# A change to a kernel

A Trainium2 kernel in raw Bass. Each change is traced through the code before it is run; then its result is given, and at the end why.

## The inputs

From the reference program:

~~~python
D_MODEL = 1024
BATCH = 1
SEQ = 2048
DEPTH = 1
CHUNK = 64
HEAD_DIM = 64
N_HEADS_A = 8
KV_A = 2
GROUP_A = N_HEADS_A // KV_A
WINDOW = 128
WINDOW_CHUNKS = WINDOW // CHUNK
N_HEADS_B = 8
Q_BLOCK = 128
WIDTH_A = N_HEADS_A * HEAD_DIM
WIDTH_B = N_HEADS_B * HEAD_DIM
MIX_WIDTH = WIDTH_A + WIDTH_B
D_FF = ((8 * D_MODEL + 3 * 256 - 1) // (3 * 256)) * 256
SPLITS = (WIDTH_A, KV_A * HEAD_DIM, KV_A * HEAD_DIM, WIDTH_B, WIDTH_B, WIDTH_B, N_HEADS_B)
IN_COLS = sum(SPLITS)
EPS = 1e-6
ATTN_SCALE = HEAD_DIM ** -0.5
NEG_INF = -1e30
kernel_name = 'hybrid_swa_sink_fox_adaln_block'
_drawn_inputs = setup_inputs
def setup_inputs(seed: int = 0) -> dict:
    key = jax.random.key(seed)
    ks = jax.random.split(key, 16)
    nrm = jax.random.normal
    D = D_MODEL
    return {
        'x': nrm(ks[0], (BATCH, SEQ, D), jnp.float32),
        'c': nrm(ks[1], (BATCH, D), jnp.float32),
        'w_ada': nrm(ks[2], (DEPTH, D, 6 * D), jnp.float32) * D ** -0.5,
        'b_ada': 0.02 * nrm(ks[3], (DEPTH, 6 * D), jnp.float32),
        'g_norm_mix': 1.0 + 0.02 * nrm(ks[4], (DEPTH, D), jnp.float32),
        'w_in': nrm(ks[5], (DEPTH, D, IN_COLS), jnp.float32) * D ** -0.5,
        'b_forget': jax.random.uniform(ks[6], (DEPTH, N_HEADS_B), jnp.float32, 1.0, 4.0),
        'sinks': 0.5 * nrm(ks[7], (DEPTH, N_HEADS_A), jnp.float32),
        'g_grp_a': 1.0 + 0.02 * nrm(ks[8], (DEPTH, WIDTH_A), jnp.float32),
        'g_grp_b': 1.0 + 0.02 * nrm(ks[9], (DEPTH, WIDTH_B), jnp.float32),
        'w_out': nrm(ks[10], (DEPTH, MIX_WIDTH, D), jnp.float32) * MIX_WIDTH ** -0.5,
        'g_norm_ffn': 1.0 + 0.02 * nrm(ks[11], (DEPTH, D), jnp.float32),
        'w_gate_up': nrm(ks[12], (DEPTH, D, 2 * D_FF), jnp.float32) * D ** -0.5,
        'w_down': nrm(ks[13], (DEPTH, D_FF, D), jnp.float32) * D_FF ** -0.5,
        'g_final': 1.0 + 0.02 * nrm(ks[14], (D,), jnp.float32),
    }
def setup_inputs(seed=0):
    import zlib
    import numpy as np
    out = dict(_drawn_inputs(seed))
    spreads = {}
    factors = {'g_norm_mix': 4.794,
     'sinks': 8.0,
     'g_grp_a': 7.115,
     'g_grp_b': 7.728,
     'g_norm_ffn': 4.846,
     'g_final': 2.917}
    for name, (base, spread) in spreads.items():
        noise = np.random.default_rng([zlib.crc32(name.encode()), seed]).standard_normal(out[name].shape)
        drawn = base * np.exp(spread * noise) if base else spread * noise
        out[name] = __import__('jax').numpy.asarray(drawn.astype(out[name].dtype))
    for name, factor in factors.items():
        out[name] = (out[name] * factor).astype(out[name].dtype)
    return out
~~~

## The kernel

This version passes the check below. Parts that the changes do not touch are left out, as marked.

~~~python
from contextlib import ExitStack
import concourse.bass as bass
from concourse import mybir
from concourse.alu_op_type import AluOpType as ALU
F32 = mybir.dt.float32
F32R = mybir.dt.float32r
ACT = mybir.ActivationFunctionType
AXX = mybir.AxisListType.X
P = 128
D = 1024
S = 2048
HD = 64
HA, KVA, HB = 8, 2, 8
GA = HA // KVA
# ... lines 15 to 17 left out
START = 128
SCALE = HD ** -0.5
INV_SCALE = 8.0
NEG = -1e30
DT = D // P
RT = S // P
RG = 512
NRG = S // RG
TPG = RG // P
# ... lines 27 to 33 left out
V_BADA, V_GMIX, V_GFFN, V_GFIN, V_GGRP = 0, 48, 56, 64, 72
V_ROWS = 80
class Core:
# ... lines 37 to 40 left out
        self.cols = self.sbuf("cols", [P, V_ROWS])
# ... lines 42 to 46 left out
    def banks(self, name, n, stack):
        return [stack.enter_context(self.nc.psum_tensor(f"{name}{i}", [P, RG], F32)) for i in range(n)]
# ... lines 49 to 57 left out
def start_counts(k):
    with k.nc.Block() as block:
        @block.gpsimd
        def _(pool):
            for sem in k.stage_sems:
                pool.sem_inc(sem, START)
def wait_apart(eng, passed, sem, value):
    eng.wait_ge(sem, value)
    eng.sem_inc(passed, 1)
def f32(ap):
    return ap.bitcast(F32)
def stage_modulation(k, c, w_ada, vectors, ident_in, ones_in):
    nc = k.nc
    CH, SL = 12, 4
    with ExitStack() as st:
# ... lines 73 to 89 left out
        with nc.Block() as block:
            @block.sync
            def _(sp):
# ... lines 93 to 98 left out
                with sp.Fori(0, CH // SL) as i:
                    for s in range(SL):
                        sp.wait_ge(prod[s], START + i)
                        sp.dma_start(w[s][:, :, :], w_view[:, :, bass.ds((i * SL + s) * RG, RG)]).then_inc(w_in[s], 16)
# ... lines 103 to 126 left out
            def _(dve):
# ... lines 128 to 130 left out
                nc.vector.tensor_copy(k.cols[:, :], small[0][:, 0:V_ROWS]).then_inc(table_used, 1)
                with dve.Fori(0, CH // SL) as i:
                    for s in range(SL):
                        dve.wait_ge(prod[s], START + i + 1)
                        nc.vector.tensor_copy(row[0:1, bass.ds((i * SL + s) * RG, RG)], acc[s][0:1, :]).then_inc(row_ready[s], 1)
                dve.wait_ge(mod_t, START + 1)
                dve.wait_ge(table_used, START + 1)
                nc.vector.tensor_add(k.mod[:, :], small[1][:, 0:48], k.cols[:, V_BADA:V_BADA + 48]).then_inc(mod_ready, 1)
                dve.wait_ge(mod_ready, START + 1)
                for a, g, j in ((k.a_mix, V_GMIX, 1), (k.a_ffn, V_GFFN, 4)):
                    nc.vector.scalar_tensor_tensor(a[:, :], k.mod[:, DT * j:DT * (j + 1)], 1.0, k.cols[:, g:g + DT],
                                                   ALU.add, ALU.mult).then_inc(mod_ready, 1)
def stage_input_norm(k, x, eps, h_hi, h_lo, stack):
    nc = k.nc
    NS = 2 * TPG
    with ExitStack() as st:
# ... lines 147 to 153 left out
        x_in = k.sems("n_x_in", NS)
# ... lines 155 to 158 left out
        with nc.Block() as block:
            @block.sync
            def _(sp):
                with sp.Fori(0, NRG // 2) as i:
                    for s in range(NS):
                        sp.wait_ge(tr_done, START + i * 2 * DT)
                        sp.dma_start(xs[s][:, :], x_rows[bass.ds(i * NS + s, 1), :, :].rearrange("o p d -> p (o d)"))\
                          .then_inc(x_in[s], 16)
            @block.scalar
            def _(act):
                with act.Fori(0, NRG // 2) as i:
                    for r in range(2):
                        for s in range(r * TPG, (r + 1) * TPG):
                            act.wait_ge(x_in[s], START + (i + 1) * 16)
# ... lines 173 to 181 left out
                        for t in range(DT):
# ... lines 183 to 185 left out
                            nc.scalar.activation(h[n % 2][:, :], tr[n % 4][:, :], ACT.Identity,
                                                 bias=k.mod[:, t:t + 1], scale=k.a_mix[:, t:t + 1]).then_inc(h_ready, 1)
# ... lines 188 to 222 left out
def stage_projection(k, w_in, b_forget, h_hi, h_lo, proj, nf_dram):
    nc = k.nc
    with ExitStack() as st:
# ... lines 226 to 242 left out
        with nc.Block() as block:
            @block.sync
            def _(sp):
                with nc.allow_non_contiguous_dma(reason="eight columns of forget gates"):
# ... lines 247 to 253 left out
            def _(pe):
                pe.wait_ge(f_split, START + 2)
                for r in range(NRG):
                    for t in range(DT):
                        a = slice(r * RG, (r + 1) * RG)
# ... lines 259 to 261 left out
                with pe.Fori(0, PT // 2) as i:
                    for s in range(2):
# ... lines 264 to 267 left out
                        for r in range(NRG):
                            a = slice(r * RG, (r + 1) * RG)
# ... lines 270 to 274 left out
            def _(act):
                act.wait_ge(f_in, START + 32)
                for r in range(NRG):
                    act.wait_ge(f_acc, START + r + 1)
                    nc.scalar.activation(logit[:, r * RG:(r + 1) * RG], acc[1][r][0:HB, :], ACT.Identity,
                                         bias=b_f[:, 0:1]).then_inc(f_chain, 1)
# ... lines 281 to 283 left out
                nc.scalar.activation(soft, soft, ACT.Exp, scale=-1.0).then_inc(f_chain, 1)
                act.wait_ge(f_chain, START + NRG + 2)
                nc.scalar.activation(soft, soft, ACT.Ln, bias=1.0).then_inc(f_chain, 1)
# ... lines 287 to 289 left out
                with act.Fori(0, PT // 2) as i:
                    for s in range(2):
                        act.wait_ge(saved[s], START + i * 16)
                        for r in range(NRG):
                            act.wait_ge(done[s], START + i * NRG + r + 1)
                            nc.scalar.activation(out[s][:, r * RG:(r + 1) * RG], acc[s][r][:, :], ACT.Copy)\
# ... lines 296 to 301 left out
            def _(dve):
# ... lines 303 to 313 left out
                split(0, 0)
                split(0, 1)
                dve.wait_ge(f_chain, START + NRG + 3)
                nc.vector.scalar_tensor_tensor(soft, logit, 0.0, soft, ALU.min, ALU.subtract).then_inc(f_dve, 1)
                dve.wait_ge(f_dve, START + 2)
                nc.vector.tensor_tensor_scan(logit, one[:, :], soft, 0.0, ALU.mult, ALU.add).then_inc(f_dve, 1)
                dve.wait_ge(f_dve, START + 3)
                nc.vector.tensor_scalar(logit, logit, -INV_SCALE, None, ALU.mult).then_inc(f_dve, 1)
                with dve.Fori(1, PT // 2) as i:
                    for s in range(2):
                        split(i, s)
def stage_attention_b(k, proj, nf_dram, mask_in, y):
    nc = k.nc
    NP = HB // 2
    units = [(hh, g) for hh in range(2) for g in (3, 2, 1, 0)]
    NU, UH = len(units), len(units) // 2
    n_tiles = [TPG * (g + 1) for _, g in units]
# ... lines 331 to 336 stand in the diff
        v_in = k.sbuf("bv_in", [HD, S], stack=st)
        q_st = [k.sbuf(f"bq{s}", [P, S], F32R, stack=st) for s in range(2)]
        k_hi = [k.sbuf(f"bk_hi{s}", [P, S], F32R, stack=st) for s in range(2)]
        k_lo = [k.sbuf(f"bk_lo{s}", [P, S], F32R, stack=st) for s in range(2)]
        v_st = [k.sbuf(f"bv{s}", [P, RT, P], F32R, stack=st) for s in range(2)]
        nf = [k.sbuf(f"b_nf{s}", [P, S], stack=st) for s in range(2)]
        pf = [k.sbuf(f"b_pf{s}", [P, RT], stack=st) for s in range(2)]
        bias = [k.sbuf(f"b_bias{s}", [P, S], stack=st) for s in range(2)]
        mask = k.sbuf("b_mask", [P, P], stack=st)
        prob = [[k.sbuf(f"b_p{s}_{t}", [P, S], stack=st) for t in range(TPG)] for s in range(2)]
        mx = k.sbuf("b_mx", [P, TPG], stack=st)
        m8 = k.sbuf("b_m8", [P, 2], stack=st)
        neg_m = k.sbuf("b_neg_m", [P, 2], stack=st)
        den = k.sbuf("b_den", [P, 2, TPG], stack=st)
        rden = k.sbuf("b_rden", [P, TPG], stack=st)
        pt_hi = [k.sbuf(f"b_pt_hi{s}", [P, RG], F32R, stack=st) for s in range(2)]
        pt_lo = [k.sbuf(f"b_pt_lo{s}", [P, RG], F32R, stack=st) for s in range(2)]
        ot = k.sbuf("b_ot", [P, RG], stack=st)
        y_half = k.sbuf("b_y_half", [P, TPG, HD], stack=st)
        y_sum = k.sbuf("b_y_sum", [P, TPG, HD], stack=st)
        y_out = k.sbuf("b_y_out", [P, RT, 2 * HD], stack=st)
        sc = k.banks("b_sc", SB, st)
        tp = k.banks("b_tp", TB, st)
        oacc = k.banks("b_oacc", 1, st)[0]
        yt = k.banks("b_yt", 1, st)[0]
        vt = k.banks("b_vt", 1, st)[0]
        names = ("mask_in", "sc_done", "sc_used", "bias_row", "bias_ready", "mx", "neg_m", "exp", "tp_done",
                 "hi_ready", "lo_ready", "o_done", "ot_ready", "yt_done", "half", "ysum", "y_ready", "rden")
        (mask_ld, sc_done, sc_used, bias_row, bias_ready, mx_ready, neg_ready, exp_done, tp_done, hi_ready, lo_ready,
         o_done, ot_ready, yt_done, half_ready, sum_ready, y_ready, rden_ready) = (k.sem("b_" + n) for n in names)
        y_saved = k.sem("b_y_saved")
        passed = k.sems("b_passed", 3)
        nf_ld = k.sems("b_nf_in", 2)
        names = ("qk_in", "v_in", "qk_hi", "qk_ready", "pf", "vt_done", "v_hi", "v_lo")
        qk_ld, v_ld, qk_hi, qk_ready, pf_ready, vt_done, v_hi, v_lo = (k.sem("b_" + n) for n in names)
        def tiles_to(u):
# ... lines 373 to 389 stand in the diff
                def load(h, m, hh, biases):
                    sp.wait_ge(qk_ready, START + m * 2)
                    for half in range(2):
                        rows = slice(half * HD, (half + 1) * HD)
                        sp.dma_start(q_in[rows, :], proj[bass.ds(QB0 + h * HD, HD), :]).then_inc(qk_ld, 16)
                        sp.dma_start(k_in[rows, :], proj[bass.ds(KB0 + h * HD, HD), :]).then_inc(qk_ld, 16)
                    sp.wait_ge(vt_done, START + m * 2)
                    sp.dma_start(v_in[:, :], proj[bass.ds(VB0 + h * HD, HD), :]).then_inc(v_ld, 16)
                    sp.wait_ge(bias_ready, START + biases)
                    sp.dma_start(nf[hh][:, :], nf_dram[bass.ds(h, 1), :].to_broadcast([P, S])).then_inc(nf_ld[hh], 16)
                sp.dma_start(mask[:, :], mask_in).then_inc(mask_ld, 16)
                load(0, 0, 0, 0)
                with sp.Fori(0, NP) as i:
                    load(i * 2 + 1, i * 2 + 1, 1, i * NT)
                    load((i * 2 + 2) % HB, i * 2 + 2, 0, i * NT + UH * TPG)
            @block.gpsimd
            def _(pool):
                pool.wait_ge(mask_ld, START + 16)
                with pool.Fori(0, NP) as i:
                    for u, (hh, g) in enumerate(units):
                        if u % UH == 0:
                            pool.wait_ge(nf_ld[hh], START + (i + 1) * 16)
                            pool.wait_ge(pf_ready, START + i * 2 + hh + 1)
                        for t in range(TPG):
                            n, q = u * TPG + t, g * TPG + t
                            ub, tb = (n - 2) // TPG, (n - 2) % TPG
                            c = tiles_to(ub - 1) + (tb + 1) * (units[ub][1] + 1)
                            wait_apart(pool, passed[0], sc_used, START + i * NK + c)
                            b = bias[n % 2]
                            nc.gpsimd.tensor_scalar(b[:, 0:(q + 1) * P], nf[hh][:, 0:(q + 1) * P], 1.0, pf[hh][:, q:q + 1],
                                                    ALU.mult, ALU.add).then_inc(bias_row, 1)
                            pool.wait_ge(bias_row, START + i * NT + n + 1)
                            nc.gpsimd.tensor_tensor(b[:, q * P:(q + 1) * P], b[:, q * P:(q + 1) * P], mask[:, :], ALU.add)\
# ... lines 423 to 448 stand in the diff
                        pe.wait_ge(exp_done, START + i * NT + (u + 1) * TPG)
                    pe.wait_ge(lo_ready, START + i * NK + n - TB + 1)
                    for t in range(max(0, j - g * TPG), TPG):
                        last = nc.tensor.transpose(tp[n % TB][:, t * P:(t + 1) * P],
                                                   prob[u % 2][t][:, j * P:(j + 1) * P], k.ident[:, :])
                    last.then_inc(tp_done, 1)
                def products(i, u, j):
                    hh, g = units[u]
                    n = K0[u] + j
                    c0 = max(0, j - g * TPG) * P
                    if j == 0:
                        pe.wait_ge(ot_ready, START + i * NU + u)
                        if u % UH == 0:
                            pe.wait_ge(v_lo, START + i * 4 + hh * 2 + 2)
                    pe.wait_ge(lo_ready, START + i * NK + n + 1)
                    nc.tensor.matmul(oacc[:, c0:RG], v_st[hh][:, j, :], pt_hi[n % 2][:, c0:RG], start=(j == 0), stop=False)
                    nc.tensor.matmul(oacc[:, c0:RG], v_st[hh][:, j, :], pt_lo[n % 2][:, c0:RG],
                                     start=False, stop=(j == n_tiles[u] - 1)).then_inc(o_done, 1)
                def finish(i, u):
                    pe.wait_ge(ot_ready, START + i * NU + u + 1)
                    pe.wait_ge(sum_ready, START + i * NU + u)
# ... lines 470 to 500 stand in the diff
                                         vt[:, :].rearrange("p (j d) -> p j d", d=HD), ACT.Copy).then_inc(v_hi, 1)
                def exps(i, n):
                    u, t = n // TPG, n % TPG
                    w = (units[u][1] * TPG + t + 1) * P
                    if t == 0:
                        act.wait_ge(rden_ready, START + i * NU + u - 1)
                    act.wait_ge(neg_ready, START + i * NT + n + 1)
# ... lines 508 to 516 stand in the diff
                        act.wait_ge(o_done, START + i * NK + n - 1)
                        nc.scalar.activation(pt_hi[n % 2][:, c0:RG], tp[n % TB][:, c0:RG], ACT.Copy).then_inc(hi_ready, 1)
                def copy_out(i, u):
                    act.wait_ge(o_done, START + i * NK + K0[u + 1])
                    act.wait_ge(yt_done, START + i * NU + u)
                    nc.scalar.activation(ot[:, :], oacc[:, :], ACT.Copy).then_inc(ot_ready, 1)
                def finish(i, u):
                    act.wait_ge(yt_done, START + i * NU + u + 1)
# ... lines 525 to 599 stand in the diff
                        nc.vector.tensor_sub(pt_lo[n % 2][:, c0:RG], tp[n % TB][:, c0:RG], f32(pt_hi[n % 2][:, c0:RG]))\
                          .then_inc(lo_ready, 1)
                def finish(i, u):
                    hh, g = units[u]
                    dve.wait_ge(exp_done, START + i * NT + (u + 1) * TPG)
                    dve.wait_ge(y_ready, START + i * NU + u)
                    nc.vector.reciprocal(rden[:, :], den[:, u % 2, :]).then_inc(rden_ready, 1)
                    dve.wait_ge(half_ready, START + i * NU + u + 1)
                    nc.vector.tensor_add(y_sum[:, :, :], yt[:, :].rearrange("p (t c) -> p t c", c=P)[:, :, 0:HD],
                                         y_half[:, :, :]).then_inc(sum_ready, 1)
                    dve.wait_ge(sum_ready, START + i * NU + u + 1)
                    dve.wait_ge(rden_ready, START + i * NU + u + 1)
                    if u == 0:
                        dve.wait_ge(y_saved, START + i * 16)
# ... lines 614 to 632 stand in the diff
    nc = k.nc
    with ExitStack() as st:
        q_in = k.sbuf("aq_in", [P, GA, S], stack=st)
        q_st = k.sbuf("aq", [P, GA, S], F32R, stack=st)
        k_in = k.sbuf("ak_in", [P, S], stack=st)
        k_hi = k.sbuf("ak_hi", [P, S], F32R, stack=st)
        k_lo = k.sbuf("ak_lo", [P, S], F32R, stack=st)
        v_in = k.sbuf("av_in", [HD, S], stack=st)
        v_st = k.sbuf("av", [P, RT, P], F32R, stack=st)
        band = k.sbuf("a_band", [P, GA, BAND], stack=st)
        sink = k.sbuf("a_sink", [P, GA], stack=st)
        prob = [k.sbuf(f"a_p{s}", [P, GA, 2 * P], stack=st) for s in range(2)]
        mx = k.sbuf("a_mx", [P, 2, GA], stack=st)
        m = k.sbuf("a_m", [P, 2, GA], stack=st)
        neg_m = k.sbuf("a_neg_m", [P, 2, GA], stack=st)
        sink_m = k.sbuf("a_sink_m", [P, 2, GA], stack=st)
        sink_e = k.sbuf("a_sink_e", [P, 2, GA], stack=st)
# ... lines 650 to 652 left out
        pt_hi = [k.sbuf(f"a_pt_hi{s}", [P, RG], F32R, stack=st) for s in range(2)]
        pt_lo = [k.sbuf(f"a_pt_lo{s}", [P, RG], F32R, stack=st) for s in range(2)]
        ot = k.sbuf("a_ot", [P, RG], stack=st)
# ... lines 656 to 658 left out
        sc = [st.enter_context(nc.psum_tensor(f"a_sc{s}", [P, GA, 2 * P], F32)) for s in range(1)]
# ... lines 660 to 662 left out
        vt = k.banks("a_vt", 2, st)
        qk_ld, v_ld, band_ld, qk_hi, qk_ready = (k.sem("a_" + n) for n in ("qk_in", "v_in", "band_in", "qk_hi", "qk_ready"))
        vt_done, v_hi, v_lo, zeroed = (k.sem("a_" + n) for n in ("vt_done", "v_hi", "v_lo", "zeroed"))
        names = ("sc_done", "logits", "mx", "m", "neg_m", "exp", "sink_e", "den", "rden", "tp_done",
                 "hi_ready", "lo_ready", "o_done", "ot_ready", "yt_done", "half", "ysum", "y_ready")
        (sc_done, logits, mx_ready, m_ready, neg_ready, exp_done, sink_done, den_ready, rden_ready, tp_done,
         hi_ready, lo_ready, o_done, ot_ready, yt_done, half_ready, sum_ready, y_ready) = (k.sem("a_" + n) for n in names)
        y_saved = k.sems("a_y_saved", 2)
        passed = k.sem("a_passed")
        tiles = [(j, a) for j in range(RT) for a in ((1,) if j == 0 else (0, 1))]
        T0 = [sum(1 for x, _ in tiles if x < j) for j in range(RT + 1)]
        NK = T0[-1]
        start_counts(k)
        with nc.Block() as block:
            @block.sync
            def _(sp):
                with sp.Fori(0, KVA) as i:
                    sp.wait_ge(qk_ready, START + i * 2)
                    for half in range(2):
                        rows = slice(half * HD, (half + 1) * HD)
                        sp.dma_start(k_in[rows, :], proj[bass.ds(KA0 + i * HD, HD), :]).then_inc(qk_ld, 16)
                        sp.dma_start(q_in[rows, :, :], proj[bass.ds(QA0 + i * GA * HD, GA * HD), :]
# ... lines 685 to 687 left out
                    sp.wait_ge(logits, START + i * RT)
# ... lines 689 to 693 left out
            def _(pe):
                with pe.Fori(0, KVA) as i:
                    for b in range(2):
                        pe.wait_ge(v_ld, START + (i + 1) * 16)
                        wait_apart(pe, passed, v_lo, START + i * 2)
                        for j in range(8):
                            last = nc.tensor.transpose(vt[b][:, j * HD:(j + 1) * HD],
                                                       v_in[:, (b * 8 + j) * P:(b * 8 + j + 1) * P], k.ident[0:HD, 0:HD])
                        last.then_inc(vt_done, 1)
                    pe.wait_ge(qk_ready, START + i * 2 + 2)
                    def scores(j):
                        pe.wait_ge(logits, START + i * RT + j)
                        c0 = HD if j else P
                        keys = slice((j - 1) * P + c0, (j + 1) * P)
                        for g in range(GA):
                            q = q_st[:, g, j * P:(j + 1) * P]
                            nc.tensor.matmul(sc[0][:, g, c0:], q, k_hi[:, keys], start=True, stop=False)
                            last = nc.tensor.matmul(sc[0][:, g, c0:], q, k_lo[:, keys], start=False, stop=True)
                        last.then_inc(sc_done, 1)
                    def products(j):
                        pe.wait_ge(exp_done, START + i * RT + j + 1)
                        pe.wait_ge(zeroed, START + 2)
                        mine = [(n, a) for n, (x, a) in enumerate(tiles) if x == j]
                        for n, a in mine:
                            pe.wait_ge(lo_ready, START + i * NK + (n - 1 if n >= 2 else 0))
                            for g in range(GA):
                                last = nc.tensor.transpose(tp[n % 2][:, g * P:(g + 1) * P],
                                                           prob[j % 2][:, g, a * P:(a + 1) * P], k.ident[:, :])
                            last.then_inc(tp_done, 1)
                        for n, a in mine:
                            if n == mine[0][0]:
                                pe.wait_ge(ot_ready, START + i * RT + j)
                            pe.wait_ge(lo_ready, START + i * NK + n + 1)
                            v = v_st[:, j - 1 + a, :]
                            nc.tensor.matmul(oacc[:, :], v, pt_hi[n % 2][:, :], start=(n == mine[0][0]), stop=False)
                            nc.tensor.matmul(oacc[:, :], v, pt_lo[n % 2][:, :], start=False, stop=(n == mine[-1][0]))\
                              .then_inc(o_done, 1)
                        pe.wait_ge(ot_ready, START + i * RT + j + 1)
                        pe.wait_ge(sum_ready, START + i * RT + j)
                        for g in range(GA):
                            last = nc.tensor.transpose(yt[:, g * P:(g + 1) * P], ot[:, g * P:(g + 1) * P], k.ident[:, :])
                        last.then_inc(yt_done, 1)
                    pe.wait_ge(v_lo, START + i * 2 + 2)
# ... lines 737 to 742 left out
            def _(act):
                with act.Fori(0, KVA) as i:
                    for b in range(2):
                        act.wait_ge(vt_done, START + i * 2 + b + 1)
                        act.wait_ge(o_done, START + i * NK)
                        nc.scalar.activation(v_st[:, b * 8:(b + 1) * 8, 0:HD],
                                             vt[b][:, :].rearrange("p (j d) -> p j d", d=HD), ACT.Copy).then_inc(v_hi, 1)
                    def exps(j):
                        act.wait_ge(neg_ready, START + i * RT + j + 1)
                        c0 = HD if j else P
                        for g in range(GA):
                            p = prob[j % 2][:, g, c0:]
                            last = nc.scalar.activation(p, p, ACT.Exp, bias=neg_m[:, j % 2, g:g + 1],
                                                        accum_out=den[:, j % 2, g:g + 1])
                        last.then_inc(exp_done, 1)
                        nc.scalar.activation(sink_e[:, j % 2, :], sink_m[:, j % 2, :], ACT.Exp).then_inc(sink_done, 1)
                    def copies(j):
                        mine = [n for n, (x, _) in enumerate(tiles) if x == j]
                        for n in mine:
                            act.wait_ge(tp_done, START + i * NK + n + 1)
                            act.wait_ge(o_done, START + i * NK + (n - 1 if n >= 2 else 0))
                            nc.scalar.activation(pt_hi[n % 2][:, :], tp[n % 2][:, :], ACT.Copy).then_inc(hi_ready, 1)
                        act.wait_ge(o_done, START + i * NK + mine[-1] + 1)
# ... lines 766 to 782 left out
            def _(dve):
                for s in range(2):
                    nc.vector.memset(prob[s][:, :, 0:HD], 0.0).then_inc(zeroed, 1)
                with dve.Fori(0, KVA) as i:
                    dve.wait_ge(qk_ld, START + (i + 1) * 64)
                    dve.wait_ge(sc_done, START + i * RT)
                    nc.vector.tensor_copy(k_hi[:, :], k_in[:, :]).then_inc(qk_hi, 1)
                    nc.vector.tensor_copy(q_st[:, :, :], q_in[:, :, :]).then_inc(qk_hi, 1)
                    dve.wait_ge(qk_hi, START + i * 2 + 2)
                    nc.vector.tensor_sub(k_lo[:, :], k_in[:, :], f32(k_hi[:, :])).then_inc(qk_ready, 1)
                    nc.vector.tensor_sub(q_st[HD:P, :, :], q_in[HD:P, :, :], f32(q_st[HD:P, :, :])).then_inc(qk_ready, 1)
                    for b in range(2):
                        dve.wait_ge(v_hi, START + i * 2 + b + 1)
                        v = v_st[:, b * 8:(b + 1) * 8, :]
                        nc.vector.tensor_sub(v[:, :, HD:P], vt[b][:, :].rearrange("p (j d) -> p j d", d=HD),
                                             f32(v[:, :, 0:HD])).then_inc(v_lo, 1)
                    def maxima(j):
# ... lines 800 to 802 left out
                        dve.wait_ge(sc_done, START + n)
                        if j == 0:
                            dve.wait_ge(band_ld, START + (i + 1) * 32)
                        dve.wait_ge(tp_done, START + i * NK + (T0[j - 1] if j >= 2 else 0))
                        nc.vector.scalar_tensor_tensor(prob[s][:, :, c0:], sc[0][:, :, c0:], SCALE, band[:, :, c0 - HD:],
                                                       ALU.mult, ALU.add).then_inc(logits, 1)
                        dve.wait_ge(logits, START + n)
                        nc.vector.reduce_max(mx[:, s, :], prob[s][:, :, c0:], AXX).then_inc(mx_ready, 1)
                        dve.wait_ge(mx_ready, START + n)
                        nc.vector.tensor_tensor(m[:, s, :], mx[:, s, :], sink[:, :], ALU.max).then_inc(m_ready, 1)
# ... lines 813 to 815 left out
                        nc.vector.tensor_scalar(neg_m[:, s, :], m[:, s, :], -1.0, None, ALU.mult).then_inc(neg_ready, 1)
                    def outputs(j):
# ... lines 818 to 820 left out
                        dve.wait_ge(exp_done, START + n)
# ... lines 822 to 824 left out
                        for x in [x for x, (u, _) in enumerate(tiles) if u == j]:
                            dve.wait_ge(hi_ready, START + i * NK + x + 1)
# ... lines 827 to 841 left out
def stage_output(k, y, x, w_out, w_gate_up, w_down, eps, out):
# ... lines 843 to 845 left out
    with ExitStack() as st:
# ... lines 847 to 888 left out
        with nc.Block() as block:
# ... lines 890 to 909 left out
            def _(pe):
# ... lines 911 to 924 left out
                with pe.Fori(0, NRG) as r:
                    pe.wait_ge(S_["scaled"], START + (r + 1) * 8)
                    for n in range(2 * DT):
# ... lines 928 to 930 left out
                        of = y_row if n < DT else x_row
# ... lines 932 to 968 left out
            def _(act):
# ... lines 970 to 978 left out
                with act.Fori(0, NRG) as r:
# ... lines 980 to 986 left out
                    for t in range(TPG):
                        for a in range(2):
                            act.wait_ge(S_["squared"], START + r * 8 + 2 * t)
                            nc.scalar.activation(junk[:, a * WA:(a + 1) * WA], y_row[t][:, a * WA:(a + 1) * WA], ACT.Square,
                                                 accum_out=ssq[:, 2 * t + a:2 * t + a + 1]).then_inc(S_["squared"], 1)
# ... lines 992 to 994 left out
                    for n in range(2 * DT):
                        t = n % DT
                        act.wait_ge(S_["tr"], START + r * (2 * DT) + n + 1)
                        if n < DT:
                            act.wait_ge(S_["h_lo"], START + r * (2 * DT) + (n - 1 if n >= 2 else 0))
                            nc.scalar.activation(tmp[n % 2][:, :], bank[n % 4][:, :], ACT.Copy,
                                                 scale=k.cols[:, V_GGRP + t:V_GGRP + t + 1]).then_inc(S_["tr_copied"], 1)
# ... lines 1002 to 1004 left out
                    for t in range(DT):
                        act.wait_ge(S_["xn"], START + r * (2 * DT) + t + 1)
                        nc.scalar.activation(tmp[t % 2][:, :], tmp[t % 2][:, :], ACT.Identity,
                                             bias=k.mod[:, 3 * DT + t:3 * DT + t + 1], scale=k.a_ffn[:, t:t + 1])\
# ... lines 1009 to 1025 left out
            def _(dve):
# ... lines 1027 to 1048 left out
                with dve.Fori(0, NRG) as r:
# ... lines 1050 to 1099 left out
                    def finish(a, t):
                        dve.wait_ge(w_used[(3 * t + 2) % NSLOT], START + r * PER + DN0 + a * 3 + (3 * t + 2) // NSLOT + 1)
                        col = bass.ds(a * 4 + t, 1)
                        nc.vector.scalar_tensor_tensor(xt[:, col, :].rearrange("p o n -> p (o n)"), bank[4 + t % 2][:, :],
                                                       k.mod[:, bass.ds(a * 4 + t + 5 * DT, 1)],
                                                       xt[:, col, :].rearrange("p o n -> p (o n)"),
                                                       ALU.mult, ALU.add).then_inc(S_["final"], 1)
# ... lines 1107 to 1176 left out
~~~

## The check

Each version is built for the chip and then run in the instruction-level simulator with its race detector on. The run must end, and the outputs must be finite and agree with the reference within bounds. A version can fail by a data race, a semaphore race, a deadlock, NaN or inf, wrong values, a read of memory that it has not written, or a refusal by the build. The simulator fills memory that was never written with NaN and refuses most reads of bytes that still belong to an earlier tile.

## Change 1, to the kernel above

~~~diff
--- before.py
+++ after.py
@@ -331,6 +331,7 @@
     K0 = [sum(n_tiles[:u]) for u in range(NU + 1)]
     NK, NT = K0[-1], NU * TPG
     SB, TB = 3, 2
+    PIECES = 6
     with ExitStack() as st:
         q_in = k.sbuf("bq_in", [P, S], stack=st)
         k_in = k.sbuf("bk_in", [P, S], stack=st)
@@ -373,17 +374,19 @@
             return K0[u + 1] if u >= 0 else K0[u + 1 + NU] - NK
         def turn(i, prepare, step, end):
             for u in range(NU):
-                for t in range(TPG):
-                    step(i, u, t)
-                    if u % UH == 2 and t in (1, 2):
+                for m in range(n_tiles[u]):
+                    step(i, u, m)
+                    if u % UH == 1 and 1 <= m < 1 + PIECES:
                         hh = 1 - u // UH
-                        prepare(i * 2 + (1 if hh else 2), hh, t - 1, i * NK + (0 if hh else K0[UH]),
+                        prepare(i * 2 + (1 if hh else 2), hh, m - 1, i * NK + (0 if hh else K0[UH]),
                                 i * NT + (0 if hh else UH * TPG), i + (1 if hh else 2))
             end(i)
-        def quarter(u, t):
-            n = n_tiles[u] // TPG
-            return range(t * n, (t + 1) * n)
-        start_counts(k)
+        def share(u, m):
+            if not u:
+                return range(0)
+            lag = 1 if n_tiles[u] == TPG else 2
+            n, of = n_tiles[u - 1], n_tiles[u] - lag
+            return range(max(0, m - lag) * n // of, max(0, m + 1 - lag) * n // of)
         with nc.Block() as block:
             @block.sync
             def _(sp):
@@ -423,26 +426,28 @@
                               .then_inc(bias_ready, 1)
             @block.tensor
             def _(pe):
-                def prepare(m, hh, b, tiles, biases, loads):
+                def prepare(m, hh, piece, tiles, biases, loads):
+                    b = piece - (PIECES - 2)
+                    if b < 0:
+                        return
                     pe.wait_ge(v_ld, START + (m + 1) * 16)
                     wait_apart(pe, passed[2], v_lo, START + m * 2 + b)
                     for j in range(8):
                         last = nc.tensor.transpose(vt[:, j * HD:(j + 1) * HD], v_in[:, (b * 8 + j) * P:(b * 8 + j + 1) * P],
                                                    k.ident[0:HD, 0:HD])
                     last.then_inc(vt_done, 1)
-                def scores(i, u, t):
+                def scores(i, u, m):
                     hh, g = units[u]
-                    q = g * TPG + t
-                    if u % UH == 0 and t == 0:
+                    t, c = m // (g + 1), m % (g + 1)
+                    q, n = g * TPG + t, K0[u] + m
+                    if u % UH == 0 and m == 0:
                         pe.wait_ge(qk_ready, START + i * 4 + hh * 2 + 2)
-                    for c in range(g + 1):
-                        n = K0[u] + t * (g + 1) + c
-                        w = RG if c < g else (t + 1) * P
-                        pe.wait_ge(sc_used, START + i * NK + (n - SB + 1 if n >= SB else 0))
-                        a, b = slice(q * P, (q + 1) * P), slice(c * RG, c * RG + w)
-                        nc.tensor.matmul(sc[n % SB][:, 0:w], q_st[hh][:, a], k_hi[hh][:, b], start=True, stop=False)
-                        nc.tensor.matmul(sc[n % SB][:, 0:w], q_st[hh][:, a], k_lo[hh][:, b], start=False, stop=True)\
-                          .then_inc(sc_done, 1)
+                    w = RG if c < g else (t + 1) * P
+                    pe.wait_ge(sc_used, START + i * NK + (n - SB + 1 if n >= SB else 0))
+                    a, b = slice(q * P, (q + 1) * P), slice(c * RG, c * RG + w)
+                    nc.tensor.matmul(sc[n % SB][:, 0:w], q_st[hh][:, a], k_hi[hh][:, b], start=True, stop=False)
+                    nc.tensor.matmul(sc[n % SB][:, 0:w], q_st[hh][:, a], k_lo[hh][:, b], start=False, stop=True)\
+                      .then_inc(sc_done, 1)
                 def transposes(i, u, j):
                     g, n = units[u][1], K0[u] + j
                     if j == 0:
@@ -470,31 +475,32 @@
                     for t in range(TPG):
                         last = nc.tensor.transpose(yt[:, t * P:(t + 1) * P], ot[:, t * P:(t + 1) * P], k.ident[:, :])
                     last.then_inc(yt_done, 1)
-                def part(i, u, t):
-                    for j in quarter(u, t):
+                def part(i, u, js):
+                    for j in js:
                         transposes(i, u, j)
                         if j:
                             products(i, u, j - 1)
-                    if t == TPG - 1:
-                        products(i, u, n_tiles[u] - 1)
-                def step(i, u, t):
-                    scores(i, u, t)
-                    if t == 0 and u >= 2:
+                        if j == n_tiles[u] - 1:
+                            products(i, u, j)
+                def step(i, u, m):
+                    scores(i, u, m)
+                    if m == 0 and u >= 2:
                         finish(i, u - 2)
-                    if u:
-                        part(i, u - 1, t)
+                    part(i, u - 1, share(u, m))
                 def end(i):
                     finish(i, NU - 2)
-                    for t in range(TPG):
-                        part(i, NU - 1, t)
+                    part(i, NU - 1, range(n_tiles[NU - 1]))
                     finish(i, NU - 1)
-                for b in range(2):
-                    prepare(0, 0, b, 0, 0, 1)
+                for piece in range(PIECES):
+                    prepare(0, 0, piece, 0, 0, 1)
                 with pe.Fori(0, NP) as i:
                     turn(i, prepare, step, end)
             @block.scalar
             def _(act):
-                def prepare(m, hh, b, tiles, biases, loads):
+                def prepare(m, hh, piece, tiles, biases, loads):
+                    b = piece - (PIECES - 2)
+                    if b < 0:
+                        return
                     act.wait_ge(vt_done, START + m * 2 + b + 1)
                     act.wait_ge(o_done, START + tiles)
                     nc.scalar.activation(v_st[hh][:, b * 8:(b + 1) * 8, 0:HD],
@@ -508,9 +514,9 @@
                     nc.scalar.activation(prob[u % 2][t][:, 0:w], prob[u % 2][t][:, 0:w], ACT.Exp,
                                          bias=neg_m[:, n % 2:n % 2 + 1], scale=SCALE,
                                          accum_out=den[:, u % 2, t:t + 1]).then_inc(exp_done, 1)
-                def part(i, u, t):
+                def part(i, u, js):
                     g = units[u][1]
-                    for j in quarter(u, t):
+                    for j in js:
                         n = K0[u] + j
                         c0 = max(0, j - g * TPG) * P
                         act.wait_ge(tp_done, START + i * NK + n + 1)
@@ -525,75 +531,79 @@
                     act.wait_ge(sum_ready, START + i * NU + u)
                     nc.scalar.activation(y_half[:, :, :], yt[:, :].rearrange("p (t c) -> p t c", c=P)[:, :, HD:P],
                                          ACT.Copy).then_inc(half_ready, 1)
-                def step(i, u, t):
-                    if t == 0 and u >= 2:
+                def step(i, u, m):
+                    t, c = m // (units[u][1] + 1), m % (units[u][1] + 1)
+                    if m == 0 and u >= 2:
                         copy_out(i, u - 2)
-                    if u or t:
+                    if c == 0 and (u or t):
                         exps(i, u * TPG + t - 1)
-                    if u:
-                        part(i, u - 1, t)
-                    if t == 0 and u >= 2:
+                    part(i, u - 1, share(u, m))
+                    if m == 0 and u >= 2:
                         finish(i, u - 2)
                 def end(i):
                     copy_out(i, NU - 2)
                     exps(i, NT - 1)
                     finish(i, NU - 2)
-                    for t in range(TPG):
-                        part(i, NU - 1, t)
+                    part(i, NU - 1, range(n_tiles[NU - 1]))
                     copy_out(i, NU - 1)
                     finish(i, NU - 1)
                     act.wait_ge(y_ready, START + (i + 1) * NU)
                     act.dma_start(y[:, bass.ds(WA + i * P, P)].rearrange("(t p) c -> p t c", p=P), y_out[:, :, :])\
                        .then_inc(y_saved, 16)
-                for b in range(2):
-                    prepare(0, 0, b, 0, 0, 1)
+                for piece in range(PIECES):
+                    prepare(0, 0, piece, 0, 0, 1)
                 with act.Fori(0, NP) as i:
                     turn(i, prepare, step, end)
                 act.wait_ge(y_saved, START + NP * 16)
             @block.vector
             def _(dve):
-                def prepare(m, hh, b, tiles, biases, loads):
-                    if b == 0:
+                def prepare(m, hh, piece, tiles, biases, loads):
+                    b = piece - (PIECES - 2)
+                    if piece == 0:
                         dve.wait_ge(qk_ld, START + (m + 1) * 64)
                         dve.wait_ge(sc_done, START + tiles)
-                        for x_hi, x_in in ((k_hi[hh], k_in), (q_st[hh], q_in)):
-                            nc.vector.tensor_copy(x_hi[:, :], x_in[:, :]).then_inc(qk_hi, 1)
+                        nc.vector.tensor_copy(k_hi[hh][:, :], k_in[:, :]).then_inc(qk_hi, 1)
+                    if piece == 1:
+                        nc.vector.tensor_copy(q_st[hh][:, :], q_in[:, :]).then_inc(qk_hi, 1)
+                    if piece == 2:
+                        dve.wait_ge(qk_hi, START + m * 2 + 1)
+                        nc.vector.tensor_sub(k_lo[hh][:, :], k_in[:, :], f32(k_hi[hh][:, :])).then_inc(qk_ready, 1)
+                    if piece == 3:
                         dve.wait_ge(qk_hi, START + m * 2 + 2)
-                        nc.vector.tensor_sub(k_lo[hh][:, :], k_in[:, :], f32(k_hi[hh][:, :])).then_inc(qk_ready, 1)
                         nc.vector.tensor_sub(q_st[hh][HD:P, :], q_in[HD:P, :], f32(q_st[hh][HD:P, :])).then_inc(qk_ready, 1)
-                    else:
                         dve.wait_ge(nf_ld[hh], START + loads * 16)
                         dve.wait_ge(bias_ready, START + biases)
                         nc.vector.tensor_scalar(pf[hh][:, :], nf[hh][:, :].rearrange("p (t c) -> p t c", c=P)[:, :, 0],
                                                 -1.0, None, ALU.mult).then_inc(pf_ready, 1)
-                    dve.wait_ge(v_hi, START + m * 2 + b + 1)
-                    v = v_st[hh][:, b * 8:(b + 1) * 8, :]
-                    nc.vector.tensor_sub(v[:, :, HD:P], vt[:, :].rearrange("p (j d) -> p j d", d=HD),
-                                         f32(v[:, :, 0:HD])).then_inc(v_lo, 1)
-                def logits(i, u, t):
+                    if b >= 0:
+                        dve.wait_ge(v_hi, START + m * 2 + b + 1)
+                        v = v_st[hh][:, b * 8:(b + 1) * 8, :]
+                        nc.vector.tensor_sub(v[:, :, HD:P], vt[:, :].rearrange("p (j d) -> p j d", d=HD),
+                                             f32(v[:, :, 0:HD])).then_inc(v_lo, 1)
+                def logits(i, u, m):
                     g = units[u][1]
-                    n, q = u * TPG + t, g * TPG + t
-                    dve.wait_ge(bias_ready, START + i * NT + n + 1)
-                    if t == 0:
+                    t, c = m // (g + 1), m % (g + 1)
+                    n, x = u * TPG + t, K0[u] + m
+                    if c == 0:
+                        dve.wait_ge(bias_ready, START + i * NT + n + 1)
+                    if m == 0:
                         dve.wait_ge(tp_done, START + i * NK + tiles_to(u - 2))
-                    for c in range(g + 1):
-                        m = K0[u] + t * (g + 1) + c
-                        w = RG if c < g else (t + 1) * P
-                        cols = slice(c * RG, c * RG + w)
-                        wait_apart(dve, passed[1], sc_done, START + i * NK + m + 1)
-                        nc.vector.tensor_tensor_reduce(out=prob[u % 2][t][:, cols], in0=sc[m % SB][:, 0:w],
-                                                       in1=bias[n % 2][:, cols], scale=1.0, scalar=INV_SCALE * NEG,
-                                                       op0=ALU.add, op1=ALU.max, accum_out=mx[:, c:c + 1])\
-                          .then_inc(sc_used, 1)
-                    dve.wait_ge(sc_used, START + i * NK + K0[u] + (t + 1) * (g + 1))
-                    nc.vector.reduce_max(m8[:, n % 2:n % 2 + 1], mx[:, 0:g + 1], AXX).then_inc(mx_ready, 1)
-                    dve.wait_ge(mx_ready, START + i * NT + n + 1)
-                    dve.wait_ge(exp_done, START + i * NT + n - 1)
-                    nc.vector.tensor_scalar(neg_m[:, n % 2:n % 2 + 1], m8[:, n % 2:n % 2 + 1], -SCALE, None,
-                                            ALU.mult).then_inc(neg_ready, 1)
-                def part(i, u, t):
+                    w = RG if c < g else (t + 1) * P
+                    cols = slice(c * RG, c * RG + w)
+                    wait_apart(dve, passed[1], sc_done, START + i * NK + x + 1)
+                    nc.vector.tensor_tensor_reduce(out=prob[u % 2][t][:, cols], in0=sc[x % SB][:, 0:w],
+                                                   in1=bias[n % 2][:, cols], scale=1.0, scalar=INV_SCALE * NEG,
+                                                   op0=ALU.add, op1=ALU.max, accum_out=mx[:, c:c + 1]).then_inc(sc_used, 1)
+                    if c == g:
+                        dve.wait_ge(sc_used, START + i * NK + x + 1)
+                        nc.vector.reduce_max(m8[:, n % 2:n % 2 + 1], mx[:, 0:g + 1], AXX).then_inc(mx_ready, 1)
+                        dve.wait_ge(mx_ready, START + i * NT + n + 1)
+                        dve.wait_ge(exp_done, START + i * NT + n - 1)
+                        nc.vector.tensor_scalar(neg_m[:, n % 2:n % 2 + 1], m8[:, n % 2:n % 2 + 1], -SCALE, None,
+                                                ALU.mult).then_inc(neg_ready, 1)
+                def part(i, u, js):
                     g = units[u][1]
-                    for j in quarter(u, t):
+                    for j in js:
                         n = K0[u] + j
                         c0 = max(0, j - g * TPG) * P
                         dve.wait_ge(hi_ready, START + i * NK + n + 1)
@@ -614,19 +624,17 @@
                     nc.vector.tensor_tensor(y_out[:, g * TPG:(g + 1) * TPG, hh * HD:(hh + 1) * HD], y_sum[:, :, :],
                                             rden[:, :].unsqueeze(2).to_broadcast([P, TPG, HD]), ALU.mult)\
                       .then_inc(y_ready, 1)
-                def step(i, u, t):
-                    logits(i, u, t)
-                    if u:
-                        part(i, u - 1, t)
-                    if t == 0 and u >= 2:
+                def step(i, u, m):
+                    logits(i, u, m)
+                    part(i, u - 1, share(u, m))
+                    if m == 1 and u >= 2:
                         finish(i, u - 2)
                 def end(i):
                     finish(i, NU - 2)
-                    for t in range(TPG):
-                        part(i, NU - 1, t)
+                    part(i, NU - 1, range(n_tiles[NU - 1]))
                     finish(i, NU - 1)
-                for b in range(2):
-                    prepare(0, 0, b, 0, 0, 1)
+                for piece in range(PIECES):
+                    prepare(0, 0, piece, 0, 0, 1)
                 with dve.Fori(0, NP) as i:
                     turn(i, prepare, step, end)
 def stage_attention_a(k, proj, band_in, sinks, y):
~~~

### Trace

1. Hunks in order.
 - Hunk 1 adds `PIECES = 6`.
 - Hunk 2 makes `turn` walk `m in range(n_tiles[u])` and call `prepare` in six pieces at `u % UH == 1`. It replaces `quarter` by `share` and deletes the line `start_counts(k)`, which touches every stage semaphore.
 - Hunk 3 (PE) gives `prepare` pieces and makes `scores` one tile per step (banks `sc[n % SB]`, semaphores `sc_used`, `sc_done`).
 - Hunk 4 (PE) makes `part` take an index range.
 - Hunks 5 to 7 (ACT) do the same for `prepare`, `part` and `step`; `exps` is issued at `c == 0`.
 - Hunk 8 (DVE) splits `prepare` over pieces 0 to 5 and splits `logits` by tile (`mx`, `m8`, `neg_m`).
 - Hunk 9 (DVE) moves `finish` to `m == 1`.

2. Tile numbers. `units` has g = 3, 2, 1, 0 twice, so `n_tiles` = 16, 12, 8, 4, 16, 12, 8, 4. `K0` = 0, 16, 28, 36, 40, 56, 68, 76, 80, giving NK = 80 and NT = 32. Old `scores` made TPG·(g+1) tiles for a unit, the same number, and the new n = K0[u] + m with t = m // (g+1), c = m % (g+1) enumerates them in the same order.

3. Does `share` cover each earlier unit exactly once? For u = 1, lag = 2, n = 16, of = 10. m = 0 and 1 give range(0, 0). m = 2 gives 0 to 1, m = 6 gives 4·16//10 = 6 to 8, and m = 11 gives 14 to 16. For u = 3, lag = 1, n = 8, of = 3: m = 0 gives none, then 0 to 2, 2 to 5, 5 to 8. For u = 4, n = 4, of = 14: m = 15 ends at 14·4//14 = 4. Unit 0 gives an empty range, so `part(i, u - 1, ...)` with u = 0 loops over nothing. Coverage is complete.

4. Do the pieces all run? At u = 1 and 5 the unit has 12 tiles, and m = 1 to 6 gives pieces 0 to 5. On PE and ACT `b = piece - 4`, so pieces 4 and 5 carry b = 0 and 1. On DVE piece 0 writes `k_hi`, 1 `q_st`, 2 `k_lo`, 3 the lower half of `q_st` and `pf`, and 4 and 5 the v halves. The increments remain two of `qk_hi`, two of `qk_ready`, one of `pf_ready` and two of `v_lo` per head.

5. Is piece 2's wait sound? `dve.wait_ge(qk_hi, START + m * 2 + 1)` expects the copy of `k_hi` first. Both increments come from DVE, whose queue the Trainium skill's PSUM page describes as strict FIFO; that page speaks of queue order, so completion order is not claimed from it. Whether the detector objects to a second increment meeting this wait is a minor doubt. It concerns only code reached after the start.

6. What does deleting `start_counts(k)` do? The helper is printed: `for sem in k.stage_sems: pool.sem_inc(sem, START)` with START = 128. It is the only printed line that raises a stage semaphore by the offset. In the removed text it stood just before `with nc.Block() as block:` of stage B. The new text runs from `share`'s `return range(...)` directly to `with nc.Block() as block:`. The hunk header counts 19 new lines, and the printed ones number 19, so no replacement is hidden there. Stage A still calls `start_counts(k)` for itself, in its own stage.

7. Are the waits changed to match? They are not. SP still has `sp.wait_ge(qk_ready, START + m * 2)`, Pool `pool.wait_ge(mask_ld, START + 16)`, PE `pe.wait_ge(v_ld, START + (m + 1) * 16)`, ACT `act.wait_ge(vt_done, START + m * 2 + b + 1)` and DVE `dve.wait_ge(qk_ld, START + (m + 1) * 64)`.

8. Run stage B's beginning with semaphores from zero.
 - SP issues the mask load, which brings `mask_ld` to 16. It then enters `load(0, 0, 0, 0)` and waits for `qk_ready` ≥ 128, with the value 0. No DMA of q, k or v is issued.
 - Pool waits for `mask_ld` ≥ 144, with the value 16.
 - PE skips pieces 0 to 3 and at piece 4 waits for `v_ld` ≥ 144, value 0.
 - ACT at piece 4 waits for `vt_done` ≥ 129, value 0.
 - DVE at piece 0 waits for `qk_ld` ≥ 192, value 0.

9. Can any of these be met later? `qk_ready` rises only by DVE pieces 2 and 3, which come behind the wait on `qk_ld`; `qk_ld` rises only from SP's loads, behind the wait on `qk_ready`. `v_ld` also comes from SP, and `vt_done` from PE behind `v_ld`. `mask_ld` has one load only. All five queues stop for ever. Could `k.sem` hand out a semaphore already at 128? The body of `k.sem` is left out, but the existence of `start_counts`, still called in stage A after its semaphores are made, shows that the raise happens there and not in the making.

10. Remaining places, briefly. In `exps`, ACT waits for `neg_ready` of row n at the next row's c = 0; DVE writes that row at c == g without needing that step, so no cycle appears. For `finish` at `m == 1`, unit 2's DVE call follows `logits` for m = 1, while ACT's `finish` follows at m = 0; `share` gives no part at m = 0, so DVE work needed by ACT's `copy_out` is already issued. PE's `scores` at u = 2, m = 1 needs `sc_used` only. `mx` is rewritten at the next row after DVE's own `mx_ready` wait, which closes that reuse. No new operand kind or buffer appears, so legality and space are unchanged.

11. Weighing. The rescheduling itself counts out correctly in the trips run. The deleted `start_counts(k)` leaves every stage-B wait 128 too high, and the first wait on each engine is unreachable on every schedule, before any data of the stage is computed. The forecast is a hang in stage B; a semaphore-race report would need the code to advance past these waits.

Verdict before the run: it deadlocks (chance of passing: 3 in 100).

### Result

The version deadlocked.

~~~text
DeadlockException: Deadlock detected!
simulate(): machine quiescent with 5 timeline(s) still parked — deadlock:
  Core 0: SP waits for DVE, DVE waits for SP.
  The program has branches, so an instruction said to be still to come may never run.
  Core 0: SP is stuck at I-1582 (DMACopy, kernel.py:397): b_qk_ready (Sem127) is 0 and must be >= 128. DVE I-3897 (TensorTensor, kernel.py:570) would add 1, but comes 3 instructions after I-3893, where DVE is stuck; 5 more instructions would add to it.
  Core 0: DVE is stuck at I-3893 (EventSemaphore, just before kernel.py:565): b_qk_in (Sem124) is 0 and must be >= 192. SP I-1582 (DMACopy, kernel.py:397) would add 16, but SP is stuck at it; 11 more instructions would add to it.
  Core 0: PL is stuck at I-1689 (RegisterMove): b_mask_in (Sem100) is 16 and must be >= 144. Everything found on this core that adds to it has run; SP I-1580 (DMACopy, kernel.py:403) is the last in program order.
  Core 0: PE is stuck at I-2007 (EventSemaphore, just before kernel.py:436): b_v_in (Sem125) is 0 and must be >= 144. SP I-1587 (DMACopy, kernel.py:400) would add 16, but comes 4 instructions after I-1582, where SP is stuck; 2 more instructions would add to it.
  Core 0: ACT is stuck at I-3219 (EventSemaphore, just before kernel.py:506): b_vt_done (Sem129) is 0 and must be >= 129. PE I-2015 (Matmult, kernel.py:436) would add 1, but comes 8 instructions after I-2007, where PE is stuck; 5 more instructions would add to it.
~~~

## Trying a fix

Steps 6 to 9 found this fault: `b_qk_ready` at 0 against 128 and `b_mask_in` at 16 against 144 both show the missing START from the deleted `start_counts(k)`. A second cycle stands behind it, which step 10 missed: in units 3 and 7 (g = 0), `share` gives `range(0, 2)` at m = 1. There ACT's `exps` for t = 0 waits for `rden_ready` from DVE's `finish(i, u - 2)`; DVE reaches that only after `part`, whose `hi_ready` wait needs ACT's `part`, queued behind `exps`. The move to `m == 1` set this off. The repair tried here is to restore the raise and put DVE's `finish` ahead of `part`; this keeps the later step, and elsewhere the share at m = 1 is empty.

~~~diff
--- before.py
+++ after.py
@@ -388,4 +388,5 @@
             n, of = n_tiles[u - 1], n_tiles[u] - lag
             return range(max(0, m - lag) * n // of, max(0, m + 1 - lag) * n // of)
+        start_counts(k)
         with nc.Block() as block:
             @block.sync
@@ -627,7 +628,7 @@
                 def step(i, u, m):
                     logits(i, u, m)
-                    part(i, u - 1, share(u, m))
                     if m == 1 and u >= 2:
                         finish(i, u - 2)
+                    part(i, u - 1, share(u, m))
                 def end(i):
                     finish(i, NU - 2)
~~~

The raise makes the first waits reachable. With `finish` first, DVE needs only ACT's `finish` from m = 0, then releases `exps`, ACT's `part` and its own `part`. `logits` at unit 3, m = 1 needs twelve exps in the first trip, all issued by m = 0. No buffer or increment count changes. The remaining doubt is `qk_hi` at piece 2, where the uncounted increment follows the counted one on DVE, so a pass is likely. Chance of passing: 88 in 100.

The patched version passed the check.

The patched version passed, so the two hunks together are enough; it was not run on a chip. The restored call cures the reported deadlock. No run restored the call alone, without the `finish` hunk, so the second cycle rests on the printed code. That hunk changes the order a little: in units 3 and 7, DVE's first two `part` tiles now follow `finish`. By the code, a `lag` of 2 for short units would break the second cycle too. The forecast's "No buffer or increment count changes" is loose: `start_counts(k)` adds `START` to each stage semaphore.

## Why change 1 failed

A wait written as `START + n`, where `n` counts the increments that can come before it, is reachable only if its semaphore is also raised by `START`. That rule comes from the body of `start_counts`, and in the starting kernel the call before stage B's block protected these waits. A chip would hang too: the code leaves the waits unreachable, and the Trainium skill's page on debugging hangs names unsatisfiable semaphore waits.

A second rule applies by the code: on an in-order queue, an engine must not wait for a result that the other engine issues behind a wait on the first engine's later work.

The trace in hindsight. Steps 6 to 9 decided it, and their cause is the real one.

Step 1 is false in counting up to "Hunk 9": the diff has seven.

Step 10 is false for `exps`: "so no cycle appears". It looked at `neg_ready` and left out the `rden_ready` wait at t = 0. So step 11's "The rescheduling itself counts out correctly" holds for the counts but not for the order of the queues.

Step 5's doubt falls away: the second `qk_hi` increment is ordered after the one that the wait counts, which is safe, and the patched version passed with that wait unchanged.

Step 9 could only infer the initial count, because the body of `k.sem` is left out; the 0 values in the message settle it.

To carry over. When a change to a stage drops a call that offsets all its semaphores, check every wait that still contains the offset. When work is split finer, walk each engine's order in the shortest unit, including waits that apply only at `t == 0`.
